# Final normalisation pass: deeper row buffer, regrouped row loads, paired stores and rescheduled norms under the last two experts

A Trainium2 kernel in raw Bass, reviewed for correctness before it was run.

## The reference

~~~python
import jax, jax.numpy as jnp
from jax import lax
import numpy as np
D_MODEL = 1024
BATCH = 1
SEQ = 256
DEPTH = 1
DEC_BATCH = 1
DEC_SEQ = 2048
PAST_LEN = 256
GRID_W = 64
MIX_GLA = 512
MIX_CONV = 512
GLA_HEADS = 4
GLA_DK = 64
GLA_DV = MIX_GLA // GLA_HEADS
GLA_KEY = GLA_HEADS * GLA_DK
GATE_RANK = 16
GATE_TAU = 16.0
CHUNK = 64
CONV_W = 31
N_EXPERTS = 16
EC_FACTOR = 2
D_EXPERT = 1024
EPS = 1e-6
IN_COLS = 2 * GLA_KEY + 2 * MIX_GLA + 2 * GATE_RANK + 2 * MIX_CONV
kernel_name = 'hymba_gla_conformer_ec_diffusion_step'
def _rmsnorm(x, g):
    xf = x.astype(jnp.float32)
    y = xf * lax.rsqrt(jnp.mean(xf * xf, axis=-1, keepdims=True) + EPS)
    return (y * g.astype(jnp.float32)).astype(x.dtype)
def _layernorm(x, g, b):
    xf = x.astype(jnp.float32)
    xc = xf - jnp.mean(xf, axis=-1, keepdims=True)
    y = xc * lax.rsqrt(jnp.mean(xc * xc, axis=-1, keepdims=True) + EPS)
    return (y * g.astype(jnp.float32) + b.astype(jnp.float32)).astype(x.dtype)
def _gla_scan(q, k, v, g, s0):
    b_, h_, t_, dk = q.shape
    dv = v.shape[-1]
    n = t_ // CHUNK
    q = q.reshape(b_, h_, n, CHUNK, dk)
    k = k.reshape(b_, h_, n, CHUNK, dk)
    v = v.reshape(b_, h_, n, CHUNK, dv)
    cum = jnp.cumsum(g.reshape(b_, h_, n, CHUNK, dk), axis=3)
    cum_last = cum[:, :, :, -1:, :]
    q_dec = q * jnp.exp(cum)
    k_inv = k * jnp.exp(-cum)
    lower = jnp.tril(jnp.ones((CHUNK, CHUNK), dtype=bool))
    scores = jnp.where(lower, jnp.einsum('bhnik,bhnjk->bhnij', q_dec, k_inv), 0.0)
    o_intra = jnp.einsum('bhnij,bhnjv->bhniv', scores, v)
    k_end = k * jnp.exp(cum_last - cum)
    upd = jnp.einsum('bhnck,bhncv->bhnkv', k_end, v)
    decay = jnp.exp(cum_last[:, :, :, 0, :])
    def step(s, inp):
        d, u = inp
        return d[..., None] * s + u, s
    s_fin, s_prev = lax.scan(step, s0, (jnp.moveaxis(decay, 2, 0), jnp.moveaxis(upd, 2, 0)))
    s_prev = jnp.moveaxis(s_prev, 0, 2)
    o_inter = jnp.einsum('bhnck,bhnkv->bhncv', q_dec, s_prev)
    return (o_intra + o_inter).reshape(b_, h_, t_, dv), s_fin
def _depthwise_conv(u, w, b):
    y = lax.conv_general_dilated(u, w[:, None, :], window_strides=(1,),
                                 padding=[(CONV_W // 2, CONV_W // 2)],
                                 dimension_numbers=('NWC', 'WIO', 'NWC'),
                                 feature_group_count=u.shape[-1])
    return y + b
def _mixer(h, grid, s0f, s0b, w_in, w_decay_f, b_decay_f, w_decay_b, b_decay_b,
           gla_norm_g, conv_w, conv_b, conv_ln_g, conv_ln_b, w_out):
    bsz, t, _ = h.shape
    proj = jnp.einsum('btd,dc->btc', h, w_in)
    o1 = GLA_KEY
    o2 = o1 + GLA_KEY
    o3 = o2 + MIX_GLA
    o4 = o3 + MIX_GLA
    o5 = o4 + GATE_RANK
    o6 = o5 + GATE_RANK
    o7 = o6 + MIX_CONV
    q, k, v, r, zf, zb, ga, gg = jnp.split(proj, [o1, o2, o3, o4, o5, o6, o7], axis=-1)
    def heads(a):
        return a.reshape(bsz, t, GLA_HEADS, -1).transpose(0, 2, 1, 3).astype(jnp.float32)
    gf = jax.nn.log_sigmoid((zf @ w_decay_f + b_decay_f).astype(jnp.float32)) / GATE_TAU
    gb = jax.nn.log_sigmoid((zb @ w_decay_b + b_decay_b).astype(jnp.float32)) / GATE_TAU
    qh = heads(q) * (GLA_DK ** -0.5)
    kh = heads(k)
    vh = heads(v)
    of, sf = _gla_scan(qh, kh, vh, heads(gf), s0f)
    def flip(a):
        return jnp.flip(a, axis=2)
    ob, sb = _gla_scan(flip(qh), flip(kh), flip(vh), flip(heads(gb)), s0b)
    o = (of + flip(ob)).transpose(0, 2, 1, 3).astype(h.dtype)
    o = _rmsnorm(o, gla_norm_g) * jax.nn.silu(r.reshape(bsz, t, GLA_HEADS, GLA_DV))
    o = o.reshape(bsz, t, MIX_GLA)
    u = ga * jax.nn.sigmoid(gg)
    if grid:
        rows = t // GRID_W
        u = _depthwise_conv(u.reshape(bsz * rows, GRID_W, MIX_CONV), conv_w, conv_b)
        u = u.reshape(bsz, t, MIX_CONV)
    else:
        u = _depthwise_conv(u, conv_w, conv_b)
    u = jax.nn.silu(_layernorm(u, conv_ln_g, conv_ln_b))
    out = jnp.einsum('btc,cd->btd', jnp.concatenate([o, u], axis=-1), w_out)
    return out, sf, sb
def _ec_moe(h, w_router, w_e_gate, w_e_up, w_e_down):
    bsz, t, _ = h.shape
    cap = EC_FACTOR * t // N_EXPERTS
    logits = jnp.einsum('btd,de->bte', h, w_router).astype(jnp.float32)
    aff = jax.nn.softmax(logits, axis=-1)
    gate, idx = lax.top_k(jnp.swapaxes(aff, 1, 2), cap)
    bidx = jnp.arange(bsz)[:, None, None]
    xs = h[bidx, idx]
    a = jnp.einsum('becd,edf->becf', xs, w_e_gate)
    u = jnp.einsum('becd,edf->becf', xs, w_e_up)
    y = jnp.einsum('becf,efd->becd', jax.nn.silu(a) * u, w_e_down)
    y = y * gate[..., None].astype(h.dtype)
    return jnp.zeros_like(h).at[bidx, idx].add(y)
def _layer(x, cond, grid, s0f, s0b, norm_mix_g, norm_ffn_g, w_mod, b_mod, w_in,
           w_decay_f, b_decay_f, w_decay_b, b_decay_b, gla_norm_g, conv_w, conv_b,
           conv_ln_g, conv_ln_b, w_out, w_router, w_e_gate, w_e_up, w_e_down):
    mod = (jax.nn.silu(cond) @ w_mod + b_mod)[:, None, :]
    sh1, sc1, gt1, sh2, sc2, gt2 = jnp.split(mod, 6, axis=-1)
    h = _rmsnorm(x, norm_mix_g) * (1.0 + sc1) + sh1
    mix, sf, sb = _mixer(h, grid, s0f, s0b, w_in, w_decay_f, b_decay_f, w_decay_b, b_decay_b,
                         gla_norm_g, conv_w, conv_b, conv_ln_g, conv_ln_b, w_out)
    x = x + gt1 * mix
    h = _rmsnorm(x, norm_ffn_g) * (1.0 + sc2) + sh2
    x = x + gt2 * _ec_moe(h, w_router, w_e_gate, w_e_up, w_e_down)
    return x, sf, sb
def setup_inputs(seed: int = 0) -> dict:
    key = jax.random.key(seed)
    ks = jax.random.split(key, 28)
    def nrm(k, shape, s):
        return jax.random.normal(k, shape, jnp.float32) * s
    st_shape = (DEC_BATCH, DEPTH, GLA_HEADS, GLA_DK, GLA_DV)
    return {
        'x_prompt': nrm(ks[0], (BATCH, SEQ, D_MODEL), 1.0),
        'x_sample': nrm(ks[1], (DEC_BATCH, DEC_SEQ, D_MODEL), 1.0),
        'state_gla_fwd': nrm(ks[2], st_shape, 1.0),
        'state_gla_bwd': nrm(ks[3], st_shape, 1.0),
        'c': nrm(ks[4], (DEC_BATCH, D_MODEL), 1.0),
        'c_ctx': nrm(ks[5], (D_MODEL,), 1.0),
        'norm_mix_g': 1.0 + nrm(ks[6], (DEPTH, D_MODEL), 0.05),
        'norm_ffn_g': 1.0 + nrm(ks[7], (DEPTH, D_MODEL), 0.05),
        'norm_final_g': 1.0 + nrm(ks[8], (D_MODEL,), 0.05),
        'w_mod': nrm(ks[9], (DEPTH, D_MODEL, 6 * D_MODEL), 0.5 * D_MODEL ** -0.5),
        'b_mod': nrm(ks[10], (DEPTH, 6 * D_MODEL), 0.01),
        'w_in': nrm(ks[11], (DEPTH, D_MODEL, IN_COLS), D_MODEL ** -0.5),
        'w_decay_f': nrm(ks[12], (DEPTH, GATE_RANK, GLA_KEY), GATE_RANK ** -0.5),
        'b_decay_f': nrm(ks[13], (DEPTH, GLA_KEY), 0.1),
        'w_decay_b': nrm(ks[14], (DEPTH, GATE_RANK, GLA_KEY), GATE_RANK ** -0.5),
        'b_decay_b': nrm(ks[15], (DEPTH, GLA_KEY), 0.1),
        'gla_norm_g': 1.0 + nrm(ks[16], (DEPTH, GLA_DV), 0.05),
        'conv_w': nrm(ks[17], (DEPTH, CONV_W, MIX_CONV), CONV_W ** -0.5),
        'conv_b': nrm(ks[18], (DEPTH, MIX_CONV), 0.01),
        'conv_ln_g': 1.0 + nrm(ks[19], (DEPTH, MIX_CONV), 0.05),
        'conv_ln_b': nrm(ks[20], (DEPTH, MIX_CONV), 0.01),
        'w_out': nrm(ks[21], (DEPTH, MIX_GLA + MIX_CONV, D_MODEL), (MIX_GLA + MIX_CONV) ** -0.5),
        'w_router': nrm(ks[22], (DEPTH, D_MODEL, N_EXPERTS), D_MODEL ** -0.5),
        'w_e_gate': nrm(ks[23], (DEPTH, N_EXPERTS, D_MODEL, D_EXPERT), D_MODEL ** -0.5),
        'w_e_up': nrm(ks[24], (DEPTH, N_EXPERTS, D_MODEL, D_EXPERT), D_MODEL ** -0.5),
        'w_e_down': nrm(ks[25], (DEPTH, N_EXPERTS, D_EXPERT, D_MODEL), D_EXPERT ** -0.5),
    }
def reference(x_prompt, x_sample, state_gla_fwd, state_gla_bwd, c, c_ctx,
              norm_mix_g, norm_ffn_g, norm_final_g, w_mod, b_mod, w_in,
              w_decay_f, b_decay_f, w_decay_b, b_decay_b, gla_norm_g,
              conv_w, conv_b, conv_ln_g, conv_ln_b, w_out, w_router,
              w_e_gate, w_e_up, w_e_down):
    xp = x_prompt
    xs = x_sample
    zero_state = jnp.zeros((x_prompt.shape[0], GLA_HEADS, GLA_DK, GLA_DV), jnp.float32)
    ctx_cond = c_ctx[None, :]
    fwd_states = []
    bwd_states = []
    for l in range(DEPTH):
        lw = (norm_mix_g[l], norm_ffn_g[l], w_mod[l], b_mod[l], w_in[l],
              w_decay_f[l], b_decay_f[l], w_decay_b[l], b_decay_b[l], gla_norm_g[l],
              conv_w[l], conv_b[l], conv_ln_g[l], conv_ln_b[l], w_out[l],
              w_router[l], w_e_gate[l], w_e_up[l], w_e_down[l])
        xp, sf, sb = _layer(xp, ctx_cond, False, zero_state, zero_state, *lw)
        fwd_states.append(sf)
        bwd_states.append(sb)
        xs, _, _ = _layer(xs, c, True,
                          state_gla_fwd[:, l].astype(jnp.float32),
                          state_gla_bwd[:, l].astype(jnp.float32), *lw)
    y_prompt = _rmsnorm(xp, norm_final_g)
    y_sample = _rmsnorm(xs, norm_final_g)
    new_state_gla_fwd = jnp.stack(fwd_states, axis=1).astype(x_prompt.dtype)
    new_state_gla_bwd = jnp.stack(bwd_states, axis=1).astype(x_prompt.dtype)
    return (y_prompt, y_sample, new_state_gla_fwd, new_state_gla_bwd)
_drawn_inputs = setup_inputs
def setup_inputs(seed=0):
    import zlib
    import numpy as np
    out = dict(_drawn_inputs(seed))
    spreads = {}
    factors = {'state_gla_fwd': 8.0,
     'state_gla_bwd': 8.0,
     'norm_ffn_g': 4.396,
     'gla_norm_g': 5.885,
     'conv_b': 8.0,
     'conv_ln_g': 6.408,
     'conv_ln_b': 8.0}
    for name, (base, spread) in spreads.items():
        noise = np.random.default_rng([zlib.crc32(name.encode()), seed]).standard_normal(out[name].shape)
        drawn = base * np.exp(spread * noise) if base else spread * noise
        out[name] = __import__('jax').numpy.asarray(drawn.astype(out[name].dtype))
    for name, factor in factors.items():
        out[name] = (out[name] * factor).astype(out[name].dtype)
    return out
~~~

## The kernel before

This version passed the check below.

Parts that the change does not touch are left out, as marked.

~~~python
import concourse.bass as bass
from concourse import mybir
from contextlib import ExitStack
D = 1024
KC = D // 128
TP, TL = 256, 2048
NTOK = TP + TL
NTILE = NTOK // 128
BT = 512
NBLK = TL // BT
H, DK, DV, CH = 4, 64, 128, 64
RANK = 16
CW = 31
GRID = 64
NE, DE = 16, 1024
CAPP, CAPL = 2 * TP // NE, 2 * TL // NE
CAP = CAPL + CAPP
EPS = 1e-6
TAU = 16.0
OQ, OK, OV, OR, OZ, OGA, OGG = 0, 256, 512, 1024, 1536, 1568, 2080
PROJ_COLS = [OGA, OGG, OK, OQ, OGA + 256, OGG + 256, OV, OV + 256, OR, OR + 256]
NPROJ, NEXP = len(PROJ_COLS), 12
MOD1, MODB = 4, 4
TAPS = 4 * CW
SPL_EXP = NPROJ
# ... lines 26 to 31 left out
M_OF = [m for m in range(NBLK + 1) for _ in range(NT3[m])]
# ... lines 33 to 40 left out
class Blk:
    def __init__(self, i=None, settled=None):
# ... lines 43 to 48 left out
        self.cond = 0 if self.prompt else 1
    def at(self, sig, j):
        return sig.base + j if self.prompt else self.i * sig.l + (sig.base + sig.p + j)
    def wait(self, eng, sig, j):
# ... lines 53 to 59 left out
def hybrid_layer(nc, x_prompt, x_sample, state_gla_fwd, state_gla_bwd, c, c_ctx, norm_mix_g, norm_ffn_g,
# ... lines 61 to 65 left out
    ALU = mybir.AluOpType
    ACT = mybir.ActivationFunctionType
    AX = mybir.AxisListType
    ctx = ExitStack()
    with ctx:
        def sb(name, shape, dt=f32):
            return ctx.enter_context(nc.sbuf_tensor(name, shape, dt))
        def sem(name):
            return ctx.enter_context(nc.semaphore(name))
        def sig(name, p, l=None):
            return Sig(sem(name), p, l)
        def dram(name, shape):
            return nc.dram_tensor(name, shape, f32, kind="Internal").ap()
# ... lines 79 to 107 left out
        def group(st, name, shape, dt=f32):
            return st.enter_context(nc.sbuf_tensor(name, shape, dt))
# ... lines 110 to 130 left out
        psum = [ctx.enter_context(nc.psum_tensor(f"bank{i}", [128, 512], f32)) for i in range(8)]
# ... lines 132 to 158 left out
        def part(name, m, h):
            return W3[name][:, h * BT:h * BT + T3[m]]
        def cat_f(m):
            return W3["cat"].rearrange("p (k t) -> p k t", k=KC)[:, :, 0:T3[m]]
        m_t = work[:, 8192:8192 + MOD1 * KC * 512].rearrange("p (n k c) -> p n k c", n=MOD1, k=KC)
        TE = NTILE * NE
        NL, TT = TL // 128, TL // 8
        W4 = carve(work5, WORK - 320, [("moe", 13400), ("aff", TE), ("mx", NTILE), ("sm", NTILE), ("affT", 384), ("gt", 384),
                    ("eq", 384), ("sel", 384), ("scan", 384), ("off", 384), ("pos", 384), ("cand", 2), ("cnx", 2),
                    ("fail", 2), ("kk", 2), ("need", 2), ("lim", 3), ("base", 3), ("cnt", 4), ("pa", TE // 2),
                    ("pb", TE // 2), ("A", NL * 16 * NE // 2), ("B", NL * 16 * NE // 2), ("Bt", NL * 16 * NE // 2),
                    ("ohp", 2 * NE * CAPP // 2), ("own", 2 * 128), ("x8", 2 * 16), ("Z", 2 * 128)])
        TAIL = 320
        KT = carve(work5[:, WORK - TAIL:WORK], TAIL, [("same", 64), ("below", 64), ("e8", 8), ("a8", 8), ("et", 16),
                                                      ("ia", 8), ("ib", 8), ("ip", CAPP // 2), ("lat", NL), ("pr", 2)])
        same_e, below_e = (KT[n].bitcast(bf16).rearrange("p (g e) -> p g e", e=NE) for n in ("same", "below"))
        own_e8, own_a8, own_et, lat_id = KT["e8"], KT["a8"], KT["et"], KT["lat"]
        iota_a, iota_b, iota_p = (KT[n].bitcast(f16) for n in ("ia", "ib", "ip"))
        pr_id = KT["pr"].bitcast(f16).rearrange("p (t c) -> p t c", c=2)
        N_CONST = 45
        SEG = ((0, 128), (128, 256), (256, 384))
        cnt_b = W4["cnt"].bitcast(bf16)
        A4, B4, Bt4 = (W4[n].bitcast(f16).rearrange("p (t e a) -> p t e a", e=NE, a=16) for n in ("A", "B", "Bt"))
        ohp = W4["ohp"].bitcast(f16).rearrange("p (t e s) -> p t e s", t=2, e=NE)
        GRP, NGRP = 3, NTILE // 3
        W5 = carve(work5, WORK, [("raw2", 2 * KC * 256), ("xg", 3 * (D + NE)), ("h32", 2 * CAP), ("sg", 2 * CAP),
                    ("hx", 2 * CAP), ("yT", 4 * CAP), ("y", 3 * D), ("gate", 4), ("ring", 2 * GRP * D),
                    ("fix", 3 * D), ("g", D), ("junk", D)])
        xg = W5["xg"].rearrange("p (t d) -> p t d", t=3)
        h32e = W5["h32"].rearrange("p (b t) -> p b t", b=2)
        sg_t = W5["sg"].rearrange("p (b t) -> p b t", b=2)
        hx_t = W5["hx"].rearrange("p (b t) -> p b t", b=2)
        yT_t = W5["yT"].rearrange("p (b t) -> p b t", b=4)
        y_t = W5["y"].rearrange("p (t d) -> p t d", t=3)
        raw2 = W5["raw2"].rearrange("p (s k c) -> p s k c", s=2, k=KC)
        gate_t = W5["gate"]
        ring = W5["ring"].rearrange("p (b d) -> p b d", b=2 * GRP)
        fix = W5["fix"].rearrange("p (t d) -> p t d", t=3)
        last_y = xg[:, :, 0:D]
        NST = NTILE + 6
        stat6 = logits.rearrange("p t e -> p (t e)")
        sq6, rt6, rc6, part6 = (stat6[:, NST * i:NST * i + NST] for i in range(4))
        ROWS = ((0, 128), (1, 128), (2, CAPP))
        V_C, V_CTX, V_GM, V_GF, V_BM, V_CB, V_LG, V_LB, V_GN, V_BD = 0, 8, 16, 24, 32, 80, 84, 88, 92, 93
        NV = 97
        s_alone = sem("s_alone")
        s_vec = sem("s_vec")
        s_cst = sem("s_cst")
        s_vconst = sem("s_vconst")
        s_vT, s_col = sem("s_vT"), sem("s_col")
        s_silc = sem("s_silc")
        s_wz = sem("s_wz")
        s_m1 = [sem(f"s_m1_{j}") for j in range(MOD1)]
        s_mu, s_mr = sig("s_mu", MOD1 + 1, MODB + 1), sig("s_mr", MOD1, MODB // 2)
# ... lines 213 to 254 left out
        r_T, r_hi, r_lo = s_uh.again(0), s_hhi.again(0), s_hlo.again(0)
        r_wo = [Sig(s_m1[i], 0, 0, 16) for i in range(3)]
        r_x = [s_xin[0].again(16, 32), s_xin[1].again(16, 32)]
        r_s2, r_r2, r_i2, r_xn, r_xT = (s_sq.again(2, 4), s_rt.again(2, 4), s_rstd.again(2, 4), s_xn.again(2, 4),
                                        s_xT.again(2, 4))
        r_x2st, r_h2st = [sem("r_x2st0"), sem("r_x2st1")], [sem("r_h2st0"), sem("r_h2st1")]
        def upto(eng, sig_, n):
            eng.wait_ge(sig_.sem, sig_.base + n)
        def piece(m, t, half):
            i = 2 * half + t if NT3[m] == 2 else (3 * half + t if t < 3 else 6 + half)
            return 2 * G3[m] + i + 1
        k_v, k_e, k_af, k_c = sem("k_v"), sem("k_e"), sem("k_af"), sem("k_c")
        k_m, k_cnt = sem("k_m"), sem("k_cnt")
        k_T = sem("k_T")
        k_tab, k_bt = sem("k_tab"), sem("k_bt")
        TAB_P, TAB_L, TAB_Z, TAB_IL = 1, 1, 10, 14
        CNT_P, CNT_L, CNT_IL = 33, 34, 34
        e_raw = [sem(f"e_raw{i}") for i in range(4)]
        e_ids, e_gat, e_gate = sem("e_ids"), sem("e_gat"), sem("e_gate")
        e_xk, e_xh, e_xhi, e_xlo = sem("e_xk"), sem("e_xh"), sem("e_xhi"), sem("e_xlo")
        e_si, e_h, e_hhi, e_hlo = sem("e_si"), sem("e_h"), sem("e_hhi"), sem("e_hlo")
        e_yT, e_yt, e_yev, e_sc = sem("e_yT"), sem("e_yt"), sem("e_yev"), sem("e_sc")
        e_u = sem("e_u")
        def halves_done(e, j, q):
            return 2 * NEXP * e + (2 * j + q + 1)
        f_x, f_st = [sem("f_x0"), sem("f_x1")], [sem("f_st0"), sem("f_st1")]
        f_sq, f_rt, f_rc = r_s2.again(NST), r_r2.again(NST), r_i2.again(NST)
        f_y, f_gx, f_wr = sem("f_y"), sem("f_gx"), sem("f_wr")
        def stage_end(eng, n):
            eng.drain().then_inc(s_ph, 1)
            eng.wait_ge(s_ph, 5 * n)
        block = ctx.enter_context(nc.Block())
        w_in_v = w_in[0].rearrange("(k p) c -> p k c", p=128)
        w_out_v = w_out[0].rearrange("(k p) c -> p k c", p=128)
        w_mod_v = w_mod[0].rearrange("(k p) c -> p k c", p=128)
        def slot(base, j):
            return (base + j) % 2
        def turn(base, per, i, j):
            return (base + j) // 2 + (per // 2) * i if not isinstance(i, int) or i else (base + j) // 2
        def wait_pos(eng, s, v):
            if isinstance(v, int) and v <= 0:
                return
            eng.wait_ge(s, v)
        @block.sync
        def _(sp):
# ... lines 300 to 377 left out
            def stage2_done(q, b):
                for s in (s_qst, s_sst, s_cstr, *s_ost, *s_rst):
                    q.wait_ge(s.sem, b.at(s, s.p if b.prompt else s.l))
            def load_qS(m):
                n, T, NC = PARK3[m], T3[m], NC3[m]
# ... lines 383 to 410 left out
            def tile_out(g):
                r0 = rows_of(g)
                sp.wait_ge(r_x2, g + 1)
                sp.dma_start(x2_rows[r0:r0 + 128, :], x3[:, g % 2, :]).then_inc(r_x2st[g % 2], 16)
                upto(sp, r_xn, g + 1)
                sp.dma_start(h2_rows[r0:r0 + 128, 0:D], xn3[:, g % 2, :]).then_inc(r_h2st[g % 2], 16)
# ... lines 417 to 448 left out
            for m in range(NBLK + 1):
# ... lines 450 to 453 left out
                for t in range(NT3[m] - 1):
                    tile_out(G3[m] + t)
                    if t == 0 and m + 2 <= NBLK:
                        load_qS(m + 2)
                        load_r(m + 2)
            tile_out(NTILE - 1)
            for q in range(2):
                sp.wait_ge(r_x2st[q], 16 * (NTILE // 2))
                sp.wait_ge(r_h2st[q], 16 * (NTILE // 2))
            stage_end(sp, 2)
            def expert_units(e, units):
                for j in units:
# ... lines 466 to 469 left out
                    else:
                        src, o = w_e_down[0, e], 256 * (j - 8)
                    wait_alone(sp, s_alone, s_lo[j % 2], 2 * ((SPL_EXP + j - 4) // 2 + 1) + NEXP * e)
                    dst = raw5[:, s] if s < 2 else raw2[:, s - 2]
                    sp.dma_start(dst, src.rearrange("(k p) c -> p k c", p=128)[:, :, o:o + 256]).then_inc(e_raw[s], 16)
            expert_units(0, range(4))
            sp.wait_ge(k_v, 5)
            sp.dma_start(h2_rows[:, D:D + NE].rearrange("(t p) e -> p t e", p=128),
                         W4["aff"].rearrange("p (t e) -> p t e", e=NE)).then_inc(k_af, 16)
            expert_units(0, range(4, NEXP))
            with sp.Fori(1, NE - 2) as e:
                expert_units(e, range(NEXP))
            def load_rows(n):
                if n == 0:
                    sp.wait_ge(e_sc, 48 * (NE - 2))
                    sp.dma_start(W5["g"], norm_final_g.partition_broadcast(128)).then_inc(f_x[0], 16)
                elif n > 1:
                    sp.wait_ge(f_st[n % 2], 16 * GRP * (n // 2))
                for t in range(GRP * n, GRP * n + GRP):
                    sp.dma_start(ring[:, t % (2 * GRP), :], x2_rows[128 * t:128 * t + 128, :]).then_inc(f_x[n % 2], 16)
            def store_rows(n):
                for t in range(GRP * n, GRP * n + GRP):
                    sp.wait_ge(f_y, t + 1)
                    dst = y_prompt[0, 128 * t:128 * t + 128, :] if t < TP // 128 else \
                        y_sample[0, 128 * t - TP:128 * t - TP + 128, :]
                    sp.dma_start(dst, ring[:, t % (2 * GRP), :]).then_inc(f_st[n % 2], 16)
            for u in range(2 * NEXP):
                expert_units(NE - 2 + u // NEXP, range(u % NEXP, u % NEXP + 1))
                if u == 7:
                    load_rows(0)
                    load_rows(1)
                if u >= 11 and u % 3 == 2:
                    store_rows((u - 11) // 3)
                if u >= 13 and u % 3 == 1:
                    load_rows((u - 13) // 3 + 2)
            store_rows(NGRP - 1)
            for q in range(2):
                sp.wait_ge(f_st[q], 16 * GRP * NGRP // 2)
        @block.scalar
        def _(act):
            def proj_hi(p, j):
                if not p.prompt or j >= NPROJ:
                    return
                if j >= 2:
                    act.wait_ge(s_uh.sem, 2 * (j - 1))
                    act.wait_ge(s_wst[j % 2], 16 * (j // 2))
                act.wait_ge(s_raw[j % 2], 16 * (j // 2 + 1))
                for q in range(2):
                    act.activation(hl[:, j % 2, q, 0], raw[:, j % 2, :, 128 * q:128 * q + 128],
                                   ACT.Copy).then_inc(s_hi, 1)
            act.wait_ge(s_cst, 18)
            act.wait_ge(s_col, 1)
            act.activation(scond[:, 0, :], col[:, V_CTX:V_CTX + 8], ACT.Silu)
# ... lines 523 to 527 left out
            def x_square(b, pb):
                for q in range(2):
                    if pb is not None:
                        pb.wait(act, s_rst[q], 0)
                for t in range(b.NT):
# ... lines 533 to 538 left out
            def x_scale(b):
                b.wait(act, s_rstd, 1)
                for t in range(b.NT):
                    act.activation(x_t[:, t, :], x_t[:, t, :], ACT.Copy, scale=stat[:, 8 + t:9 + t]).then_inc(s_xn.sem, 1)
            def modulate(b, t):
                b.wait(act, s_xT, t + 1)
# ... lines 545 to 556 left out
            def stage2(b, nb):
                n = 0 if b.prompt else b.i + 1
                T = b.T
# ... lines 560 to 566 left out
                for h in range(H):
                    b.wait(act, s_min, h + 1)
                    act.activation(W2["B"][:, h * T:(h + 1) * T], psum[4 + h][:, 0:T], ACT.Abs,
                                   bias=col[:, V_BD + h:V_BD + h + 1]).then_inc(s_abs.sem, 1)
                sigmoid(b, 1, 0)
                b.wait(act, s_abs, 4)
                act.activation(W2["B"][:, 0:H * T], W2["B"][:, 0:H * T], ACT.Exp, scale=-1.0).then_inc(s_ln.sem, 1)
                b.wait(act, s_ln, 1)
                act.activation(W2["B"][:, 0:H * T], W2["B"][:, 0:H * T], ACT.Ln, bias=1.0).then_inc(s_ln.sem, 1)
                sigmoid(b, 1, 1)
                proj_hi(b, 3)
# ... lines 578 to 581 left out
                b.wait(act, s_g, 1)
                act.activation(W2["B"][:, 0:H * T], W2["C"][:, 0:H * T], ACT.Exp, scale=1.0 / TAU).then_inc(s_ex.sem, 1)
                b.wait(act, s_cl, 2)
                act.activation(dec[:, n, :, 0:b.NC], W2["cl"][:, 0:H * b.NC].rearrange("p (h c) -> p h c", h=H),
                               ACT.Exp, scale=1.0 / TAU).then_inc(s_D.sem, 1)
                b.wait(act, s_cl, 3)
                act.activation(W2["A"][:, 0:H * T], W2["A"][:, 0:H * T], ACT.Exp, scale=1.0 / TAU).then_inc(s_ex.sem, 1)
                act.activation(W2["C"][:, 0:H * T], W2["C"][:, 0:H * T], ACT.Exp, scale=-1.0 / TAU)\
                   .then_inc(s_ex.sem, 1)
# ... lines 591 to 637 left out
            def mod_row(b, q):
                b.wait(act, s_mu, 2 * q + 2)
                act.activation(W2["A"][0:2, 512 * q:512 * q + 512], psum[2 + q][0:2, :], ACT.Copy).then_inc(s_mr.sem, 1)
            def copies(b, j, half, name, scale, done):
                half_done(b, j, half)
                if name == "k":
# ... lines 644 to 657 left out
            def values(b, j):
                b.wait(act, s_dk, 2)
                for q in range(b.NT // 2):
                    half_done(b, j, 1 if b.prompt else q)
                    act.activation(v_t[:, 2 * q:2 * q + 2, 256 * (j - 6):256 * (j - 6) + 256],
                                   psum[2 * (j % 2) + q][:, :].rearrange("p (t c) -> p t c", t=2), ACT.Copy)\
                       .then_inc(s_v.sem, 1)
            def gate(b, rt):
                j, q = 8 + rt // 2, rt % 2
                half_done(b, j, q)
# ... lines 668 to 701 left out
            def stat_roots(m):
                act.wait_ge(r_st, m + 1)
                wait_pos(act, r_bc, 5 * m)
                act.activation(W3["rs"][0:5, 0:T3[m]], psum[7][0:5, 0:T3[m]], ACT.Sqrt, bias=eps[0:5, :],
                               scale=1.0 / DV).then_inc(r_sr, 1)
            def conv_silu(m):
                for ct in range(4):
                    act.wait_ge(r_cn, 4 * m + ct + 1)
                    c = cat_f(m)[:, 4 + ct, :]
                    act.activation(c, c, ACT.Silu, scale=col[:, V_LG + ct:V_LG + ct + 1],
                                   bias=col[:, V_LB + ct:V_LB + ct + 1]).then_inc(r_si, 1)
            def cat_hi(m, t, half):
                act.wait_ge(r_si if half else r_on, 4 * m + 4)
# ... lines 715 to 725 left out
            def token(g):
# ... lines 727 to 730 left out
                act.activation(stat[:, 4 + g % 4:5 + g % 4], stat[:, g % 4:g % 4 + 1], ACT.Sqrt, bias=eps[:, :],
                               scale=1.0 / D).then_inc(r_r2.sem, 1)
                upto(act, r_i2, g + 1)
                act.activation(xn3[:, g % 2, :], x3[:, g % 2, :], ACT.Copy, scale=stat[:, 8 + g % 4:9 + g % 4])\
# ... lines 735 to 799 left out
            act.wait_ge(k_v, 2)
            act.activation(W4["aff"], W4["aff"], ACT.Exp).then_inc(k_e, 1)
            def ehi(e, j):
                s = j % 4
# ... lines 804 to 811 left out
            for t in range(NL):
                if t % 4 == 0:
                    act.wait_ge(k_tab, TAB_L + 2 * (t // 4 + 1))
                act.activation(Bt4[:, t], B4[:, t], ACT.Copy, scale=lat_id[:, t:t + 1]).then_inc(k_bt, 1)
            def xe_hi(e, k):
                act.wait_ge(e_xh, 8 * e + (k + 1))
                act.activation(xe_hl[:, 0, k, :], h32e[:, k % 2, :], ACT.Copy).then_inc(e_xhi, 1)
            def gate_out(e, ft, q):
                act.wait_ge(e_u, halves_done(e, ft - q, q))
                wait_pos(act, e_h, 8 * e + max(ft - 1, 0))
                act.activation(sg_t[:, ft % 2, :], psum[q][:, 0:CAP], ACT.Silu).then_inc(e_si, 1)
            def hidden_hi(e, ft):
                act.wait_ge(e_h, 8 * e + (ft + 1))
                act.activation(he_hl[:, 0, ft, :], hx_t[:, ft % 2, :], ACT.Copy).then_inc(e_hhi, 1)
            def down_out(e, j, q):
                d = 2 * (j - 8) + q
                act.wait_ge(e_u, halves_done(e, j, q))
                wait_pos(act, e_yt, 8 * e + max(d - 3, 0))
                act.activation(yT_t[:, d % 4, 0:CAPL], psum[2 * (j % 2) + q][:, 0:CAPL], ACT.Copy,
                               scale=mod[:, 40 + d, 1:2])
                act.activation(yT_t[:, d % 4, CAPL:CAP], psum[2 * (j % 2) + q][:, CAPL:CAP], ACT.Copy,
                               scale=mod[:, 40 + d, 0:1]).then_inc(e_yT, 1)
            def square(t, n, src, d0, d1, out):
                if t > 0:
                    upto(act, f_sq, t)
                act.activation(W5["junk"][0:n, d0:d1], src[0:n, d0:d1], ACT.Square, accum_out=out).then_inc(f_sq.sem, 1)
            def roots(n):
                act.wait_ge(f_x[n % 2], 16 * GRP * (n // 2 + 1) + (16 if n % 2 == 0 else 0))
                for t in range(GRP * n, GRP * n + GRP):
                    square(t, 128, ring[:, t % (2 * GRP), :], 0, D, sq6[:, t:t + 1])
                upto(act, f_sq, GRP * n + GRP)
                act.activation(rt6[:, GRP * n:GRP * n + GRP], sq6[:, GRP * n:GRP * n + GRP], ACT.Sqrt, bias=eps[:, :],
                               scale=1.0 / D).then_inc(f_rt.sem, GRP)
            def fix_roots():
                act.wait_ge(f_gx, 96)
                for i, n in ROWS:
                    t = NTILE + i
                    square(t, n, fix[:, i, :], 0, D, sq6[0:n, t:t + 1])
                for i, n in ROWS:
                    t = NTILE + i
                    upto(act, f_sq, t + 1)
                    act.activation(rt6[0:n, t:t + 1], sq6[0:n, t:t + 1], ACT.Sqrt, bias=eps[0:n, :],
                                   scale=1.0 / D).then_inc(f_rt.sem, 1)
            def last_roots():
                act.wait_ge(e_yev, 8 * (NE - 1) + 6)
                for i, n in ROWS:
                    t = NTILE + 3 + i
                    square(t, n, last_y[:, i, :], 0, 768, sq6[0:n, t:t + 1])
                for i, n in ROWS:
                    t = NTILE + 3 + i
                    upto(act, f_sq, t + 1)
                    act.activation(part6[0:n, i:i + 1], sq6[0:n, t:t + 1], ACT.Identity, bias=eps[0:n, :],
                                   scale=1.0 / D).then_inc(f_sq.sem, 1)
                act.wait_ge(e_yev, 8 * NE)
                for i, n in ROWS:
                    square(NTILE + 9 + i, n, last_y[:, i, :], 768, D, part6[0:n, 3 + i:4 + i])
                for i, n in ROWS:
                    upto(act, f_sq, NTILE + 10 + i)
                    act.activation(rt6[0:n, NTILE + 3 + i:NTILE + 4 + i], part6[0:n, 3 + i:4 + i], ACT.Sqrt,
                                   bias=part6[0:n, i:i + 1], scale=1.0 / D).then_inc(f_rt.sem, 1)
            def expert(e, last, u=None):
                for j in range(NEXP):
                    more = j + 2 < NEXP or not last
                    if more and j != 7:
                        ehi(e, j + 2)
                    for q in range(2):
                        if j < 8 and j % 2 == 0:
                            gate_out(e, j + q, q)
                        elif j < 8:
                            hidden_hi(e, j - 1 + q)
                        else:
                            down_out(e, j, q)
                    if j == 7:
                        ehi(e, j + 2)
                    if 7 <= j < 11 and not last:
                        xe_hi(e + 1, 2 * (j - 7))
                        xe_hi(e + 1, 2 * (j - 7) + 1)
                    if u is not None and 4 <= u + j < 4 + 3 * NGRP and (u + j) % 3 == 1:
                        roots((u + j - 4) // 3)
                    if u is not None and u + j == 21:
                        fix_roots()
            for k in range(KC):
                xe_hi(0, k)
            expert(0, False)
            with act.Fori(0, NE - 3) as i:
                expert(i + 1, False)
            expert(NE - 2, False, 0)
            expert(NE - 1, True, NEXP)
            last_roots()
        @block.gpsimd
        def _(pool):
            made = [0]
            def step():
                made[0] += 1
                pool.wait_ge(s_cst, made[0])
            pool.memset(ident[:, :], 0.0).then_inc(s_cst, 1)
# ... lines 908 to 937 left out
            step()
            pool.memset(eps[:, :], EPS).then_inc(s_cst, 1)
            step()
            pool.wait_ge(s_wz, 1)
# ... lines 942 to 949 left out
            def next_w(b, j, q):
                wait_alone(pool, s_alone, s_uh.sem, b.at(s_uh, 2 * (j - 2) + (2 if j - 2 in (6, 7) else q + 1)))
                load_w(b, j, q)
            def first_w(b, pb, j, q):
                wait_alone(pool, s_alone, s_uh.sem, pb.at(s_uh, 2 * (NPROJ - 2 + j) + q + 1))
                if pb.prompt:
                    wait_alone(pool, s_alone, s_wst[j % 2], 16 * (NPROJ // 2))
# ... lines 957 to 1038 left out
                    .then_inc(e_xlo, 1)
            def expert(e, last):
                if not last:
                    pool.wait_ge(e_gat, 48 * e + 48)
                    pool.wait_ge(e_xk, 8 * e + 8)
                    pool.wait_ge(e_gate, e + 1)
                    gather(e + 1, 2 * e + 2)
                    for k in range(KC):
                        xe_lo(e + 1, k)
                if last:
                    return
                wait_pos(pool, e_sc, 48 * e)
                pool.tensor_copy(ids_s[:, :], ids[:, e, :]).then_inc(e_ids, 1)
                wait_alone(pool, s_alone, e_ids, 2 * e + 3)
                if isinstance(e, int) and e == NE - 2:
                    for q in range(2):
                        pool.wait_ge(f_x[q], 16 * GRP * NGRP // 2 + (16 if q == 0 else 0))
                wait_alone(pool, s_alone, e_yev, 8 * e + 8)
                for t, n in ((0, 128), (1, 128), (2, CAPP)):
                    pool.indirect_dma_start(x2_rows[:, :], bass.IndirectOffsetOnAxis(ap=ids_s[0:n, t:t + 1], axis=0),
                                            y_t[0:n, t, :], None, compute_op=ALU.add).then_inc(e_sc, 16)
            pool.wait_ge(k_c, N_CONST + 1)
            pool.wait_ge(k_af, 16)
            pool.wait_ge(k_tab, TAB_IL)
            gather(0, 1)
            for k in range(KC):
                xe_lo(0, k)
            expert(0, False)
            with pool.Fori(0, NE - 3) as i:
                expert(i + 1, False)
            expert(NE - 2, False)
            pool.wait_ge(e_sc, 48 * (NE - 1))
            pool.wait_ge(e_gate, NE)
            for e, rows in ((NE - 1, last_y), (NE - 2, fix)):
                for t, n in ROWS:
                    pool.indirect_dma_start(rows[0:n, t, :], None, x2_rows[:, :],
                                            bass.IndirectOffsetOnAxis(ap=ids[0:n, e, t:t + 1], axis=0)).then_inc(f_gx, 16)
            def rows_out(e, t, n, rows):
                at = ids_y[0:n, e - (NE - 2), t:t + 1] if t < 2 else ids[0:n, e, t:t + 1]
                dst = y_sample[0] if t < 2 else y_prompt[0]
                pool.indirect_dma_start(dst, bass.IndirectOffsetOnAxis(ap=at, axis=0), rows[0:n, t, :], None)\
                    .then_inc(f_wr, 16)
            for q in range(2):
                pool.wait_ge(f_st[q], 16 * GRP * NGRP // 2)
            for t, n in ROWS:
                pool.wait_ge(f_y, NTILE + t + 1)
                rows_out(NE - 2, t, n, fix)
            pool.wait_ge(f_wr, 48)
            for t, n in ROWS:
                pool.wait_ge(f_y, NTILE + 3 + t + 1)
                rows_out(NE - 1, t, n, last_y)
            pool.wait_ge(f_wr, 96)
        @block.tensor
        def _(pe):
            pe.wait_ge(s_vec, 16 * 16)
            pe.wait_ge(s_cst, 18)
            pe.transpose(psum[0][:, 0:NV], vecs[0:NV, :], ident[0:NV, 0:NV]).then_inc(s_vT, 1)
            for ct in range(4):
                last = pe.transpose(psum[1][:, 32 * ct:32 * ct + CW], w_cv[:, 128 * ct:128 * ct + 128],
# ... lines 1098 to 1100 left out
            def three(out, lh, ll, rh, rl, first, last_):
                pe.matmul(out, lh, rh, start=first, stop=False)
                pe.matmul(out, lh, rl, start=False, stop=False)
                return pe.matmul(out, ll, rh, start=False, stop=last_)
            def proj_half(b, j, q):
                s = j % 2
# ... lines 1107 to 1139 left out
            def stage2(b, nb):
                T = b.T
# ... lines 1142 to 1213 left out
            def mod_back(b):
                wait_alone(pe, s_alone, s_mr.sem, b.at(s_mr, MODB // 2))
                for j in range(2 * MODB):
                    last = pe.transpose(psum[2][:, 2 * j:2 * j + 2], W2["A"][0:2, 128 * j:128 * j + 128],
                                        ident[0:2, 0:2])
                last.then_inc(s_mu.sem, 1)
            def scores(b, t):
                T = b.T
# ... lines 1222 to 1255 left out
            def inter(m):
                T = T3[m]
# ... lines 1258 to 1408 left out
            for g in range(2):
                pe.transpose(psum[0][:, 128 * g:128 * g + 128], W4["aff"][:, 2 * NE + 128 * g:2 * NE + 128 * g + 128],
                             ident[:, :])
            pe.transpose(psum[0][0:2 * NE, 256:384], W4["aff"][:, 0:2 * NE], ident[:, :]).then_inc(k_T, 1)
            pe.wait_ge(k_c, N_CONST)
            for i in range(30):
# ... lines 1415 to 1425 left out
            pe.transpose(psum[2][:, 256:256 + 2 * NE], W4["pos"][0:2 * NE, 256:384], ident[0:2 * NE, 0:2 * NE])\
              .then_inc(k_T, 1)
            pe.wait_ge(k_tab, TAB_P)
            for e in range(NE):
# ... lines 1430 to 1507 left out
        def _(dve):
# ... lines 1509 to 1514 left out
            dve.wait_ge(s_col, 2)
            def mod_tiles(b, t0, cnt):
                b.wait(dve, s_mu, MOD1 + 1 if b.prompt else MODB + 1)
                bias = col[:, bass.ds(V_BM + t0, cnt)].unsqueeze(2).broadcast_to([128, cnt, 2])
                dve.tensor_tensor(mod[:, bass.ds(t0, cnt), :],
                                  psum[7 if b.prompt else 2][:, 0:2 * cnt].rearrange("p (t c) -> p t c", c=2),
                                  bias, ALU.add).then_inc(s_modv.sem, 1)
            def norm_scale(n, m0, g, A):
                dve.tensor_scalar(A[:, :, :], mod[:, m0:m0 + 8, :], 1.0, None, ALU.add).then_inc(s_vconst, 1)
# ... lines 1524 to 1539 left out
            def stage2(b, nb):
                T, NC = b.T, b.NC
                A, B, C = (W2[x][:, 0:H * T] for x in "ABC")
# ... lines 1543 to 1629 left out
            ORDER = [CW // 2] + [w for w in range(CW) if w != CW // 2]
# ... lines 1631 to 1843 left out
            link(dve.tensor_tensor(aff, logits[:, :, :], W4["mx"].unsqueeze(2).broadcast_to([128, NTILE, NE]),
                                   ALU.subtract))
            dve.wait_ge(k_e, 1)
            link(dve.tensor_reduce(W4["sm"], aff, AX.X, ALU.add))
            link(dve.reciprocal(W4["sm"], W4["sm"]))
# ... lines 1849 to 1856 left out
            link(dve.memset(cand, 1 << 29))
            dve.wait_ge(k_T, 1)
            dve.tensor_copy(affT[:, 0:256], psum[0][:, 0:256])
            link(dve.tensor_copy(affT[0:2 * NE, 256:384], psum[0][0:2 * NE, 256:384]))
# ... lines 1861 to 1906 left out
            ins.then_inc(k_m, 1)
            dve.wait_ge(k_T, 2)
            pa, pb = W4["pa"].bitcast(f16), W4["pb"].bitcast(f16)
            link(dve.tensor_copy(pa[:, 256:288], psum[2][:, 256:288]))
# ... lines 1911 to 1986 left out
            def hidden(e, j):
# ... lines 1988 to 1994 left out
                for q in range(2):
                    ft = j - 1 + q
                    dve.wait_ge(e_hhi, 8 * e + (ft + 1))
                    dve.tensor_tensor(he_hl[:, 1, ft, :], hx_t[:, ft % 2, :], he_hl[:, 0, ft, :].bitcast(f32),
                                      ALU.subtract).then_inc(e_hlo, 1)
            def norm_rows(t, n, src):
                upto(dve, f_rt, t + 1)
                dve.reciprocal(rc6[0:n, t:t + 1], rt6[0:n, t:t + 1]).then_inc(f_rc.sem, 1)
                upto(dve, f_rc, t + 1)
                dve.scalar_tensor_tensor(out=src[0:n, :], in0=src[0:n, :], scalar=rc6[0:n, t:t + 1], in1=W5["g"][0:n, :],
                                         op0=ALU.mult, op1=ALU.mult).then_inc(f_y, 1)
            def expert(e, before, last_e, u=None):
                for j in range(NEXP):
                    more = j + 2 < NEXP or not last_e
                    if more and j != 7:
                        elo(e, j + 2)
                    if j == 0:
                        if before is not None:
                            out_rows(before, 6)
                            out_rows(before, 7)
                        gate_cols(e)
                    if j < 8 and j % 2 == 1:
                        hidden(e, j)
                    if j == 7:
                        elo(e, j + 2)
                    if j >= 9:
                        out_rows(e, 2 * (j - 9))
                        out_rows(e, 2 * (j - 9) + 1)
                    if 7 <= j < 11 and not last_e:
                        gather_mod(e + 1, 2 * (j - 7))
                        gather_mod(e + 1, 2 * (j - 7) + 1)
                    if u is not None and 5 <= u + j < 5 + 3 * NGRP and (u + j) % 3 == 2:
                        for t in range(u + j - 5, u + j - 5 + GRP):
                            norm_rows(t, 128, ring[:, t % (2 * GRP), :])
                    if u is not None and u + j == 22:
                        for i, n in ROWS:
                            norm_rows(NTILE + i, n, fix[:, i, :])
            elo(0, 0)
            elo(0, 1)
            for k in range(KC):
                gather_mod(0, k)
            expert(0, None, False)
            with dve.Fori(0, NE - 3) as i:
                expert(i + 1, i, False)
            expert(NE - 2, NE - 3, False, 0)
            expert(NE - 1, NE - 2, True, NEXP)
            out_rows(NE - 1, 6)
            out_rows(NE - 1, 7)
            for i, n in ROWS:
                norm_rows(NTILE + 3 + i, n, last_y[:, i, :])
_INS = ['x_prompt', 'x_sample', 'state_gla_fwd', 'state_gla_bwd', 'c', 'c_ctx', 'norm_mix_g', 'norm_ffn_g',
        'norm_final_g', 'w_mod', 'b_mod', 'w_in', 'w_decay_f', 'b_decay_f', 'w_decay_b', 'b_decay_b', 'gla_norm_g',
        'conv_w', 'conv_b', 'conv_ln_g', 'conv_ln_b', 'w_out', 'w_router', 'w_e_gate', 'w_e_up', 'w_e_down']
_OUTS = [((1, TP, D), 'float32'), ((1, TL, D), 'float32'), ((1, 1, H, DK, DV), 'float32'),
         ((1, 1, H, DK, DV), 'float32')]
def kernel(**inputs):
# ... lines 2051 to 2056 left out
    for name in _INS:
        a = _np.ascontiguousarray(inputs[name])
        arrays[f"in_{name}_dram"] = a
        args.append(nc.dram_tensor(f"in_{name}_dram", a.shape, _mybir.dt.from_np(a.dtype), kind="ExternalInput").ap())
    for i, (shape, dtype) in enumerate(_OUTS):
        dt = _mybir.dt.from_np(_np.dtype(dtype))
        args.append(nc.dram_tensor(f"out_{i}_dram", shape, dt, kind="ExternalOutput").ap())
# ... lines 2064 to 2067 left out
~~~

## The change

The final RMS-norm of all 18 row tiles is spread over the last two experts' work in finer steps, so that row traffic finishes earlier and hides better. The ring grows from six to eight tiles, and the idle `fix` buffer lends three more, so eleven tiles can be loaded at once. Loads come in four groups, each with its own completion semaphore (two are finished ones, reused with a base), and stores go out in pairs on two alternating semaphores. Squares, roots and row scaling are redistributed over the expert steps, and the gathers into `fix` now wait for every store.

~~~diff
--- before.py
+++ after.py
@@ -179,11 +179,10 @@
         SEG = ((0, 128), (128, 256), (256, 384))
         cnt_b = W4["cnt"].bitcast(bf16)
         A4, B4, Bt4 = (W4[n].bitcast(f16).rearrange("p (t e a) -> p t e a", e=NE, a=16) for n in ("A", "B", "Bt"))
         ohp = W4["ohp"].bitcast(f16).rearrange("p (t e s) -> p t e s", t=2, e=NE)
-        GRP, NGRP = 3, NTILE // 3
         W5 = carve(work5, WORK, [("raw2", 2 * KC * 256), ("xg", 3 * (D + NE)), ("h32", 2 * CAP), ("sg", 2 * CAP),
-                    ("hx", 2 * CAP), ("yT", 4 * CAP), ("y", 3 * D), ("gate", 4), ("ring", 2 * GRP * D),
+                    ("hx", 2 * CAP), ("yT", 4 * CAP), ("y", 3 * D), ("gate", 4), ("ring", 8 * D),
                     ("fix", 3 * D), ("g", D), ("junk", D)])
         xg = W5["xg"].rearrange("p (t d) -> p t d", t=3)
         h32e = W5["h32"].rearrange("p (b t) -> p b t", b=2)
         sg_t = W5["sg"].rearrange("p (b t) -> p b t", b=2)
@@ -191,10 +190,14 @@
         yT_t = W5["yT"].rearrange("p (b t) -> p b t", b=4)
         y_t = W5["y"].rearrange("p (t d) -> p t d", t=3)
         raw2 = W5["raw2"].rearrange("p (s k c) -> p s k c", s=2, k=KC)
         gate_t = W5["gate"]
-        ring = W5["ring"].rearrange("p (b d) -> p b d", b=2 * GRP)
+        ring = W5["ring"].rearrange("p (b d) -> p b d", b=8)
         fix = W5["fix"].rearrange("p (t d) -> p t d", t=3)
+        LOADS = (0, 6, 11, 15, NTILE)
+        STORED = (32 * 5, 32 * 4)
+        def row_tile(t):
+            return ring[:, t, :] if t < 8 else fix[:, t - 8, :] if t < 11 else ring[:, t - 11, :]
         last_y = xg[:, :, 0:D]
         NST = NTILE + 6
         stat6 = logits.rearrange("p t e -> p (t e)")
         sq6, rt6, rc6, part6 = (stat6[:, NST * i:NST * i + NST] for i in range(4))
@@ -276,9 +279,10 @@
         e_yT, e_yt, e_yev, e_sc = sem("e_yT"), sem("e_yt"), sem("e_yev"), sem("e_sc")
         e_u = sem("e_u")
         def halves_done(e, j, q):
             return 2 * NEXP * e + (2 * j + q + 1)
-        f_x, f_st = [sem("f_x0"), sem("f_x1")], [sem("f_st0"), sem("f_st1")]
+        f_x = [Sig(sem("f_x0"), 0), Sig(sem("f_x1"), 0), Sig(k_T, 0, 0, 2), Sig(k_e, 0, 0, 1)]
+        f_st = [sem("f_st0"), sem("f_st1")]
         f_sq, f_rt, f_rc = r_s2.again(NST), r_r2.again(NST), r_i2.again(NST)
         f_y, f_gx, f_wr = sem("f_y"), sem("f_gx"), sem("f_wr")
         def stage_end(eng, n):
             eng.drain().then_inc(s_ph, 1)
@@ -481,31 +485,29 @@
                 expert_units(e, range(NEXP))
             def load_rows(n):
                 if n == 0:
                     sp.wait_ge(e_sc, 48 * (NE - 2))
-                    sp.dma_start(W5["g"], norm_final_g.partition_broadcast(128)).then_inc(f_x[0], 16)
-                elif n > 1:
-                    sp.wait_ge(f_st[n % 2], 16 * GRP * (n // 2))
-                for t in range(GRP * n, GRP * n + GRP):
-                    sp.dma_start(ring[:, t % (2 * GRP), :], x2_rows[128 * t:128 * t + 128, :]).then_inc(f_x[n % 2], 16)
-            def store_rows(n):
-                for t in range(GRP * n, GRP * n + GRP):
+                    sp.dma_start(W5["g"], norm_final_g.partition_broadcast(128)).then_inc(f_x[0].sem, 16)
+                for t in range(LOADS[n], LOADS[n + 1]):
+                    if t >= 11 and t % 2 == 1:
+                        sp.wait_ge(f_st[(t - 11) // 2 % 2], 32 * ((t - 11) // 4 + 1))
+                    sp.dma_start(row_tile(t), x2_rows[128 * t:128 * t + 128, :]).then_inc(f_x[n].sem, 16)
+            def store_pair(n):
+                for t in (2 * n, 2 * n + 1):
                     sp.wait_ge(f_y, t + 1)
                     dst = y_prompt[0, 128 * t:128 * t + 128, :] if t < TP // 128 else \
                         y_sample[0, 128 * t - TP:128 * t - TP + 128, :]
-                    sp.dma_start(dst, ring[:, t % (2 * GRP), :]).then_inc(f_st[n % 2], 16)
+                    sp.dma_start(dst, row_tile(t)).then_inc(f_st[n % 2], 16)
             for u in range(2 * NEXP):
                 expert_units(NE - 2 + u // NEXP, range(u % NEXP, u % NEXP + 1))
-                if u == 7:
-                    load_rows(0)
-                    load_rows(1)
-                if u >= 11 and u % 3 == 2:
-                    store_rows((u - 11) // 3)
-                if u >= 13 and u % 3 == 1:
-                    load_rows((u - 13) // 3 + 2)
-            store_rows(NGRP - 1)
+                if u in (7, 8):
+                    load_rows(u - 7)
+                if 12 <= u < 12 + NTILE // 2:
+                    store_pair(u - 12)
+                if u in (14, 16):
+                    load_rows(2 if u == 14 else 3)
             for q in range(2):
-                sp.wait_ge(f_st[q], 16 * GRP * NGRP // 2)
+                sp.wait_ge(f_st[q], STORED[q])
         @block.scalar
         def _(act):
             def proj_hi(p, j):
                 if not p.prompt or j >= NPROJ:
@@ -834,20 +836,45 @@
             def square(t, n, src, d0, d1, out):
                 if t > 0:
                     upto(act, f_sq, t)
                 act.activation(W5["junk"][0:n, d0:d1], src[0:n, d0:d1], ACT.Square, accum_out=out).then_inc(f_sq.sem, 1)
-            def roots(n):
-                act.wait_ge(f_x[n % 2], 16 * GRP * (n // 2 + 1) + (16 if n % 2 == 0 else 0))
-                for t in range(GRP * n, GRP * n + GRP):
-                    square(t, 128, ring[:, t % (2 * GRP), :], 0, D, sq6[:, t:t + 1])
-                upto(act, f_sq, GRP * n + GRP)
-                act.activation(rt6[:, GRP * n:GRP * n + GRP], sq6[:, GRP * n:GRP * n + GRP], ACT.Sqrt, bias=eps[:, :],
-                               scale=1.0 / D).then_inc(f_rt.sem, GRP)
-            def fix_roots():
+            def squares(t0, t1):
+                n = sum(t0 >= z for z in LOADS[1:])
+                upto(act, f_x[n], 16 * (LOADS[n + 1] - LOADS[n]) + (16 if n == 0 else 0))
+                for t in range(t0, t1):
+                    square(t, 128, row_tile(t), 0, D, sq6[:, t:t + 1])
+            def roots(t0, t1):
+                upto(act, f_sq, t1)
+                act.activation(rt6[:, t0:t1], sq6[:, t0:t1], ACT.Sqrt, bias=eps[:, :],
+                               scale=1.0 / D).then_inc(f_rt.sem, t1 - t0)
+            def norms(at):
+                if at in (4, 5, 6):
+                    squares(3 * at - 12, 3 * at - 9)
+                if at == 5:
+                    roots(0, 6)
+                if at == 7:
+                    squares(9, 11)
+                if at == 8:
+                    roots(6, 11)
+                if at in (10, 11):
+                    squares(2 * at - 9, 2 * at - 7)
+                if at == 11:
+                    roots(11, 15)
+                if at == 12:
+                    squares(15, 17)
+                if at == 13:
+                    squares(17, 18)
+                    roots(15, 18)
+                if at == 18:
+                    fix_squares()
+                if at == 20:
+                    fix_roots()
+            def fix_squares():
                 act.wait_ge(f_gx, 96)
                 for i, n in ROWS:
                     t = NTILE + i
                     square(t, n, fix[:, i, :], 0, D, sq6[0:n, t:t + 1])
+            def fix_roots():
                 for i, n in ROWS:
                     t = NTILE + i
                     upto(act, f_sq, t + 1)
                     act.activation(rt6[0:n, t:t + 1], sq6[0:n, t:t + 1], ACT.Sqrt, bias=eps[0:n, :],
@@ -885,12 +912,10 @@
                         ehi(e, j + 2)
                     if 7 <= j < 11 and not last:
                         xe_hi(e + 1, 2 * (j - 7))
                         xe_hi(e + 1, 2 * (j - 7) + 1)
-                    if u is not None and 4 <= u + j < 4 + 3 * NGRP and (u + j) % 3 == 1:
-                        roots((u + j - 4) // 3)
-                    if u is not None and u + j == 21:
-                        fix_roots()
+                    if u is not None:
+                        norms(u + j)
             for k in range(KC):
                 xe_hi(0, k)
             expert(0, False)
             with act.Fori(0, NE - 3) as i:
@@ -1050,10 +1075,10 @@
                 wait_pos(pool, e_sc, 48 * e)
                 pool.tensor_copy(ids_s[:, :], ids[:, e, :]).then_inc(e_ids, 1)
                 wait_alone(pool, s_alone, e_ids, 2 * e + 3)
                 if isinstance(e, int) and e == NE - 2:
-                    for q in range(2):
-                        pool.wait_ge(f_x[q], 16 * GRP * NGRP // 2 + (16 if q == 0 else 0))
+                    for n in range(4):
+                        upto(pool, f_x[n], 16 * (LOADS[n + 1] - LOADS[n]) + (16 if n == 0 else 0))
                 wait_alone(pool, s_alone, e_yev, 8 * e + 8)
                 for t, n in ((0, 128), (1, 128), (2, CAPP)):
                     pool.indirect_dma_start(x2_rows[:, :], bass.IndirectOffsetOnAxis(ap=ids_s[0:n, t:t + 1], axis=0),
                                             y_t[0:n, t, :], None, compute_op=ALU.add).then_inc(e_sc, 16)
@@ -1068,8 +1093,10 @@
                 expert(i + 1, False)
             expert(NE - 2, False)
             pool.wait_ge(e_sc, 48 * (NE - 1))
             pool.wait_ge(e_gate, NE)
+            for q in range(2):
+                pool.wait_ge(f_st[q], STORED[q])
             for e, rows in ((NE - 1, last_y), (NE - 2, fix)):
                 for t, n in ROWS:
                     pool.indirect_dma_start(rows[0:n, t, :], None, x2_rows[:, :],
                                             bass.IndirectOffsetOnAxis(ap=ids[0:n, e, t:t + 1], axis=0)).then_inc(f_gx, 16)
@@ -1077,10 +1104,8 @@
                 at = ids_y[0:n, e - (NE - 2), t:t + 1] if t < 2 else ids[0:n, e, t:t + 1]
                 dst = y_sample[0] if t < 2 else y_prompt[0]
                 pool.indirect_dma_start(dst, bass.IndirectOffsetOnAxis(ap=at, axis=0), rows[0:n, t, :], None)\
                     .then_inc(f_wr, 16)
-            for q in range(2):
-                pool.wait_ge(f_st[q], 16 * GRP * NGRP // 2)
             for t, n in ROWS:
                 pool.wait_ge(f_y, NTILE + t + 1)
                 rows_out(NE - 2, t, n, fix)
             pool.wait_ge(f_wr, 48)
@@ -2022,12 +2047,12 @@
                         out_rows(e, 2 * (j - 9) + 1)
                     if 7 <= j < 11 and not last_e:
                         gather_mod(e + 1, 2 * (j - 7))
                         gather_mod(e + 1, 2 * (j - 7) + 1)
-                    if u is not None and 5 <= u + j < 5 + 3 * NGRP and (u + j) % 3 == 2:
-                        for t in range(u + j - 5, u + j - 5 + GRP):
-                            norm_rows(t, 128, ring[:, t % (2 * GRP), :])
-                    if u is not None and u + j == 22:
+                    if u is not None and 6 <= u + j < 6 + NTILE // 2:
+                        for t in (2 * (u + j - 6), 2 * (u + j - 6) + 1):
+                            norm_rows(t, 128, row_tile(t))
+                    if u is not None and u + j == 21:
                         for i, n in ROWS:
                             norm_rows(NTILE + i, n, fix[:, i, :])
             elo(0, 0)
             elo(0, 1)
~~~

## The check

The check is the build for the chip, then a run in the instruction-level simulator with its race detector on. The run must end, and the outputs must be finite and agree with the reference within bounds. The ways it can end:

A. it passes
B. a data race: two accesses to the same memory (SBUF, PSUM or DRAM) that nothing orders, a PSUM bank conflict among them
C. a semaphore race: a wait that different increments can meet, or an increment or clear that is not ordered with a wait and can change what the wait sees
D. deadlock or hang: instructions wait on each other for ever, whether the build finds the cycle, the simulator stops, or the run times out
E. NaN or inf turns up in an output or on the way
F. wrong values: finite, but they differ from the reference by more than the check allows
G. a read of memory that was never written or still holds another tile's data, or an access out of bounds
H. the build refuses the kernel: no space, an operand or instruction that the hardware rules do not allow, or a check of the builder such as low-precision accumulation
I. the chip stops the program with an error

## The review, before the run

**Store semaphores and slot reuse (least trusted).** `store_pair(n)` issues two DMAs of 16 on `f_st[n % 2]`. `load_rows` reuses `ring[t - 11]` after `sp.wait_ge(f_st[(t - 11) // 2 % 2], 32 * ((t - 11) // 4 + 1))`. The thresholds per tile are:
- t=11 waits `f_st[0]` ≥ 32, for pair 0.
- t=13 waits `f_st[1]` ≥ 32, for pair 1.
- t=15 waits `f_st[0]` ≥ 64, for pairs 0 and 2.
- t=17 waits `f_st[1]` ≥ 64, for pairs 1 and 3.

As totals these match the slots. The SP order matters too. At u=12 it issues pair 0 and at u=13 pair 1. At u=14 it runs `store_pair(2)` first and only then `load_rows(2)`.

When SP waits for `f_st[0]` ≥ 32, four stores (tiles 0, 1, 4, 5) can be in flight on that semaphore, worth 64. Tile 0 plus tile 4 also make 32 while tile 1 is still being read from `ring[1]`, which t=12 then overwrites.

Nothing closes this. SP has not waited on `f_st` before, and `sp.wait_ge(f_y, t + 1)` orders the norm, not the earlier store. u=16 repeats it: `store_pair(4)` precedes the `f_st[0]` ≥ 64 wait, with 96 issued on it by then. The `f_st[1]` waits are clean, because pair 3 goes out at u=15 and pair 5 at u=17.

The Trainium skill's DMA page says completion is not FIFO per issuing engine, and that two DMAs in flight on one semaphore can satisfy a wait meant for the first. The previous version avoided this: loads at u=13, 16, 19 and 22 waited on one parity before that parity's next store group was issued.

**Load semaphores.** Each group has its own semaphore, and ACT and Pool wait for the whole group: 16·6+16=112, 80, 2+64=66 and 1+48=49. The visible code increments `k_T` twice and `k_e` once, matching the bases. Mixing compute and DMA increments on one semaphore is unusual. The old waits (`k_T` 1 and 2, `k_e` 1) are long past, so this looks ordered unless a builder rule objects.

**`fix` reuse.** Tiles 8 to 10 live in `fix`. Pool now waits `f_st[q]` ≥ `STORED[q]` before gathering into it. Five even pairs give 160 and four odd pairs give 128, so this is safe. The same wait also covers the later `rows_out`.

**x2 rows.** The scatter of expert NE-2 waits for all four load groups. Load 0 waits `e_sc` ≥ 48·(NE−2). Both are ordered.

**Counts.** Squares cover 0–2, 3–5, 6–8, 9–10, 11–12, 13–14, 15–16 and 17, each tile once and in order. Root increments are 6+5+4+3=18, then three for `fix`. DVE norms run two tiles per step at steps 6 to 14, so `f_y` reaches 18.

**Deadlock.**
- ACT step 10 needs load 2 (SP u=14), which needs DVE step 8.
- ACT step 12 needs load 3 (u=16), which needs DVE step 10.
- DVE step 11 needs the roots of ACT step 11, and DVE step 13 those of ACT step 13.
- ACT step 18 needs the gathers, which need the last store at u=20 and so DVE step 14.

Each dependency points backwards, so no cycle appears.

**Space.** W5 grows from 24436 to 26484 columns. `WORK` is not shown, so a failed carve is possible. `fix` and `ring` overlap stage-4 tables, but those are finished before the `e_sc` wait.

**Numerics.** The square, root and scale formulas are unchanged. No unwritten row is read.

Chances: A 0.24, B 0.08, C 0.57, D 0.02, E 0.01, F 0.01, G 0.01, H 0.05, I 0.01.

Forecast: C

## The result

The version failed with a semaphore race.

~~~text
SemaphoreRace: SP (I-669) waits for semaphore $251 f_st0 >= 32, which can be met by SP (I-651) (incremented it to 16), SP (I-653) (incremented it to 32) and also by SP (I-665) (incremented it to 48), SP (I-667) (incremented it to 64): on hardware the wait may pass after either.
~~~

## The repair

A later version passed the same check. Against the failing version:

~~~diff
--- before.py
+++ after.py
@@ -482,35 +482,37 @@
                          W4["aff"].rearrange("p (t e) -> p t e", e=NE)).then_inc(k_af, 16)
             expert_units(0, range(4, NEXP))
             with sp.Fori(1, NE - 2) as e:
                 expert_units(e, range(NEXP))
             def load_rows(n):
                 if n == 0:
                     sp.wait_ge(e_sc, 48 * (NE - 2))
                     sp.dma_start(W5["g"], norm_final_g.partition_broadcast(128)).then_inc(f_x[0].sem, 16)
                 for t in range(LOADS[n], LOADS[n + 1]):
-                    if t >= 11 and t % 2 == 1:
-                        sp.wait_ge(f_st[(t - 11) // 2 % 2], 32 * ((t - 11) // 4 + 1))
                     sp.dma_start(row_tile(t), x2_rows[128 * t:128 * t + 128, :]).then_inc(f_x[n].sem, 16)
+            def load_again(n):
+                sp.wait_ge(f_st[n % 2], 32 * (n // 2 + 1))
+                for t in range(11 + 2 * n, min(13 + 2 * n, NTILE)):
+                    sp.dma_start(row_tile(t), x2_rows[128 * t:128 * t + 128, :]).then_inc(f_x[2 + n // 2].sem, 16)
             def store_pair(n):
                 for t in (2 * n, 2 * n + 1):
                     sp.wait_ge(f_y, t + 1)
                     dst = y_prompt[0, 128 * t:128 * t + 128, :] if t < TP // 128 else \
                         y_sample[0, 128 * t - TP:128 * t - TP + 128, :]
                     sp.dma_start(dst, row_tile(t)).then_inc(f_st[n % 2], 16)
             for u in range(2 * NEXP):
                 expert_units(NE - 2 + u // NEXP, range(u % NEXP, u % NEXP + 1))
                 if u in (7, 8):
                     load_rows(u - 7)
+                if 13 <= u < 17:
+                    load_again(u - 13)
                 if 12 <= u < 12 + NTILE // 2:
                     store_pair(u - 12)
-                if u in (14, 16):
-                    load_rows(2 if u == 14 else 3)
             for q in range(2):
                 sp.wait_ge(f_st[q], STORED[q])
         @block.scalar
         def _(act):
             def proj_hi(p, j):
                 if not p.prompt or j >= NPROJ:
                     return
                 if j >= 2:
                     act.wait_ge(s_uh.sem, 2 * (j - 1))
~~~

## Which parts matter

Each of these was run through the same check:

- only the part of the repair at lines 491 to 494 (from `if t >= 11 and t % 2 == 1:`) of the failing version: passed the check

## Why

**The fault.** Three pieces of code combine to cause it:
- `store_pair` gives every even pair the same semaphore through `.then_inc(f_st[n % 2], 16)`, two DMAs at a time.
- `load_rows` waits for a partial total on it: `sp.wait_ge(f_st[(t - 11) // 2 % 2], 32 * ((t - 11) // 4 + 1))`.
- The issuing loop calls `store_pair(u - 12)` first and then, at u=14 and u=16, `load_rows(2 if u == 14 else 3)`.

SP's order on `f_st[0]`, counted out:
1. At u=12, pair 0 (tiles 0 and 1) is issued. The semaphore can reach 32.
2. At u=13, pair 1 goes to `f_st[1]`.
3. At u=14, pair 2 (tiles 4 and 5) is issued to `f_st[0]`. It can now reach 64.
4. At the same u=14, `load_rows(2)` starts with t=11 and waits for `f_st[0]` ≥ 32.

SP has not waited on `f_st[0]` before that, so all four stores may be outstanding. The tool lists exactly these: I-651 and I-653 raise it to 16 and 32, then I-665 and I-667 to 48 and 64. The wait, I-669, comes after all four. It is meant for pair 0, and increments of pair 2 can meet it.

By the same count, the t=15 wait for 64 at u=16 stands behind pairs 0, 2 and 4, worth 96. The one message printed does not mention it. The two `f_st[1]` waits are exact: only pair 1 precedes the first (32), and only pairs 1 and 3 precede the second (64).

**The whole repair.** It drops the wait from `load_rows` and adds `load_again(n)`, called at u=13 to 16 before that step's `store_pair`. The totals then match what has been issued:

| u | wait | pairs issued on that semaphore |
|---|---|---|
| 13 | `f_st[0]` ≥ 32 | 0 |
| 14 | `f_st[1]` ≥ 32 | 1 |
| 15 | `f_st[0]` ≥ 64 | 0, 2 |
| 16 | `f_st[1]` ≥ 64 | 1, 3 |

Each wait asks for everything outstanding, so no other increment can stand in. This cures the ambiguity and keeps a real completion wait before a slot is overwritten. Tiles 11–14 still count on `f_x[2]` and 15–17 on `f_x[3]`, so the waits in ACT and Pool need no edit.

**What the partial run decides.** The part at lines 491 to 494 passed alone. In that version `load_again` is defined but never called. `load_rows(2)` and `load_rows(3)` still run at u=14 and u=16, after that step's stores, with no `f_st` wait before their DMAs.

Deleting all four `f_st` waits from `load_rows`, the two ambiguous ones among them, is therefore enough for the check. The changes in the u loop are not needed to pass: they restore the wait in a form that can be met in only one way. The part by itself removes the objection by removing the ordering wait, so it is the weaker remedy.

**Not settled.** The partial run also shows that the check reports no memory race when a load overwrites a ring slot that an earlier store on the same SP queue reads. It may treat the earlier read as ordered by the queue, or it may not follow that hazard; no run shown tells which.

## On a chip

The wait itself can pass early on a chip: the Trainium skill's page "DMA: Bandwidth & Descriptors" describes two in-flight DMAs on one semaphore filling each other's count, with stale data seen on trn2. Whether a store would then send overwritten rows is not shown: both DMAs use the SP queue, and the same page says an earlier descriptor has finished reading once a later one on that engine's queue completes, which may protect this reuse, though it advises waiting on the completion semaphore.

## The review in hindsight

The forecast was right. The deciding step was listing SP's issue order at u=14: "it runs `store_pair(2)` first and only then `load_rows(2)`", then counting 64 outstanding against a wait for 32. The tool names the same four stores. The review also rightly cleared the `f_st[1]` waits and contrasted the old load and store order.

One statement went further than the runs show. "Nothing closes this" holds for the wait, but it came directly after the claim that t=12 overwrites `ring[1]` while tile 1 is still being read. The run with no `f_st` wait in `load_rows` passed, so the check does not need that wait for the memory. The store and the load share the SP queue; the review cited that completion is not FIFO per issuing engine, but did not weigh what the same page says about an earlier descriptor's reads. The ambiguity of the wait was certain; the damage to the data was not.

## What to carry to other kernels

When DMAs are regrouped or reordered, go to each wait and add up every increment that can have been issued on that semaphore by then, those that earlier waits retired included, since the threshold is a running total. If the sum exceeds the threshold, no earlier wait has shown the threshold reached, and the excess was issued without a wait for the intended transfers, a later transfer may meet the wait in place of the intended one. Put the wait before the next issue on that semaphore, or give each in-flight slot its own. A version that passes because such a wait was deleted has not been shown to keep the ordering the wait was written for.
